# A change to a kernel

A Trainium2 kernel in raw Bass. Each change is traced through the code before it is run; then its result is given, and at the end why.

## The inputs

From the reference program:

~~~python
D_MODEL = 1024
BATCH = 1
SEQ = 256
DEPTH = 2
POOL_WINDOWS = (2, 4, 8, 16)
POOL_WIDTH = 512
POOL_GROUP = POOL_WIDTH // len(POOL_WINDOWS)
N_HEADS = 8
HEAD_DIM = 64
ATTN_WIDTH = N_HEADS * HEAD_DIM
MOBA_BLOCK = 256
MOBA_TOP_K = 3
Q_CHUNK = 64
ROPE_THETA = 10000.0
N_BRANCH = 2
IN_WIDTH = POOL_WIDTH + 3 * ATTN_WIDTH + N_BRANCH * D_MODEL
D_FF = 2816
EPS = 1e-6
NEG = -1e30
GRID_W = 64
NA_HEADS = 8
NA_HEAD_DIM = 64
NA_WIN_ROWS = 8
NA_WIN_COLS = 16
NA_W = NA_HEADS * NA_HEAD_DIM
RET_HEADS = 4
RET_QK_DIM = 128
RET_V_DIM = 256
RET_CHUNK = 128
RET_QK_W = RET_HEADS * RET_QK_DIM
RET_V_W = RET_HEADS * RET_V_DIM
ROPE_BASE = 10000.0
IN_SIZES = (NA_W, NA_W, NA_W, RET_QK_W, RET_QK_W, RET_V_W, RET_V_W, D_MODEL, D_MODEL)
IN_SPLITS = tuple(int(s) for s in np.cumsum(IN_SIZES)[:-1])
D_IN = int(sum(IN_SIZES))
CONV_W = 3
PLE_DIM = 256
LN_EPS = 1e-5
GN_EPS = 1e-6
DEEPNORM_ALPHA = (2.0 * DEPTH) ** 0.25
DEEPNORM_BETA = (8.0 * DEPTH) ** -0.25
def setup_inputs(seed=0):
    out = dict(first_inputs(seed))
    for name, value in second_inputs(seed + 1).items():
        if name != "x":
            out[name + "_2"] = value
    return out
def setup_inputs(seed=0):
    import zlib
    import numpy as np
    out = dict(_drawn_inputs(seed))
    spreads = {}
    factors = {'q_norm': 4.513,
     'k_norm': 4.336,
     'na_rpb_2': 59.161,
     'ret_decay_f_2': 24.512,
     'ret_decay_b_2': 24.624,
     'w_branch_a_2': 2.713,
     'conv_b_2': 8.0}
    for name, (base, spread) in spreads.items():
        noise = np.random.default_rng([zlib.crc32(name.encode()), seed]).standard_normal(out[name].shape)
        drawn = base * np.exp(spread * noise) if base else spread * noise
        out[name] = __import__('jax').numpy.asarray(drawn.astype(out[name].dtype))
    for name, factor in factors.items():
        out[name] = (out[name] * factor).astype(out[name].dtype)
    return out
~~~

## The kernel

This version passes the check below. Parts that the changes do not touch are left out, as marked.

~~~python
from contextlib import ExitStack
import numpy as np
import concourse.bass as bass
from concourse import mybir
F32 = mybir.dt.float32
# ... lines 6 to 12 stand in the diff
DT = D // P
TT = T // P
DEPTH = 2
D_FF = 2816
PAIRS = D_FF // T
HEADS, HEAD_DIM = 8, 64
HALVES = HEADS // 2
WINDOWS = (2, 4, 8, 16)
POOL_EDGE = max(WINDOWS)
RET_HEADS, RET_QK, RET_V = 4, 128, 256
# ... lines 23 to 29 stand in the diff
NEG = -1e30
# ... lines 31 to 36 stand in the diff
MIX1 = 24
MIX2 = 42
CHUNKS = (2 * FFN_CHUNKS + MIX1, MIX2 + FFN_CHUNKS)
USES = tuple(c // SLOTS for c in CHUNKS)
STREAM = DEPTH * sum(CHUNKS)
# ... lines 42 to 44 left out
FT = 2 * D_FF // P
C_G1, C_B1, C_G2, C_B2, C_TAP, C_CONVB = 0, 8, 16, 24, 32, 32 + 3 * FT
# ... lines 47 to 54 stand in the diff
K_WIN = K_DIST + 2 * TT * T
K_EDGE = K_WIN + GRID_W
CONSTS = K_EDGE + len(WINDOWS) * POOL_EDGE
class Signal:
    def __init__(self, sem, hybrid, second=0, setup=0, between=0):
        self.sem = sem
        self.per = (hybrid, second)
        self.before = (setup, setup + DEPTH * hybrid + between)
class Place:
    def __init__(self, kind, layer):
        self.kind, self.layer = kind, layer
    def at(self, signal, n):
        return self.layer * signal.per[self.kind] + (signal.before[self.kind] + n)
# ... lines 68 to 70 left out
    for n, (kind, i) in enumerate((("A", 0), ("B", 0), ("A", 1), ("B", 1), ("D", 0))):
        step(kind, i, c0 + n, 0)
    with eng.Fori(0, PAIRS - 3) as turn:
        for n, (kind, lag) in enumerate((("A", 0), ("B", 0), ("D", 1))):
            step(kind, turn + (2 - lag), c0 + 5 + n, turn)
    for n, (kind, lag) in enumerate((("A", 0), ("B", 0), ("D", 1))):
        step(kind, PAIRS - 1 - lag, c0 + FFN_CHUNKS - 4 + n, 0)
    step("D", PAIRS - 1, c0 + FFN_CHUNKS - 1, 0)
def hybrid_and_neighbourhood_kernel(nc, xT, stream, cols1, cols2, pool_w, pT, rpb, consts, out):
    ctx = ExitStack()
    with ctx:
        def sb(name, shape, dt=F32):
            return ctx.enter_context(nc.sbuf_tensor(name, shape, dt))
        def sem(name):
            return ctx.enter_context(nc.semaphore(name))
        def signal(name, hybrid, second=0, setup=0, between=0):
            return Signal(sem(name), hybrid, second, setup, between)
# ... lines 88 to 91 left out
        in_hi = sb("in_hi", [P, DT, T], F32R)
# ... lines 93 to 101 left out
        konst = sb("konst", [P, CONSTS])
# ... lines 103 to 107 left out
        eps6, eps5, minus_half, floor0 = small[:, 0:1], small[:, 1:2], small[:, 2:3], small[:, 7:8]
        decay = sb("decay", [P, 4, DEPTH * 2 * RET_HEADS])
        ms = sb("ms", [P, TT])
        rs = sb("rs", [P, TT])
        floor = sb("floor", [P, TT])
        qk_var = sb("qk_var", [P, TT, 2 * HEADS])
        qk_rs = sb("qk_rs", [P, TT, 2 * HEADS])
        k_cols = sb("k_cols", [P, TT, 2 * P])
        weigh = sb("weigh", [P, TT, P])
        stat = sb("stat", [P, 2, 8])
        group = sb("group", [P, 2, TT, 12])
# ... lines 119 to 124 stand in the diff
        area3 = sb("area3", [P, DT, T])
        area4 = sb("area4", [P, HEADS * ROW_STEPS * GRID_W])
        area5 = sb("area5", [P, DT, T])
        work = area0
        work_of = (area0, area2, area0, area0)
        qk = area0
# ... lines 131 to 142 left out
        silu_g = area4[:, 0:DT * T].rearrange("p (f t) -> p f t", f=DT)
        ret_qk = area2
        ret_v = area3[:, :, :].rearrange("p f t -> p (f t)").rearrange("p (a n) -> p a n", a=TT)
# ... lines 146 to 151 stand in the diff
        banks = [ctx.enter_context(nc.psum_tensor(f"bank{b}", [P, 2, T], F32)) for b in range(8)]
        rstd_norm, rstd_ln = banks[6][:, 1, :], banks[7][:, 1, :]
        def flat(ap):
            return ap.rearrange("p a t -> p (a t)")
# ... lines 156 to 163 stand in the diff
        later = konst[:, K_DIST:K_DIST + TT * T]
        earlier = konst[:, K_DIST + TT * T:K_DIST + 2 * TT * T]
        window = konst[:, K_WIN:K_WIN + GRID_W]
        edge = konst[:, K_EDGE:CONSTS].rearrange("p (g t) -> p g t", g=len(WINDOWS))
# ... lines 168 to 182 left out
        sq_ready = signal("sq_ready", 3 * HALVES, setup=HALVES)
# ... lines 184 to 204 left out
        mix_evac = signal("mix_evac", 16, 32)
# ... lines 206 to 208 left out
        qk_var_ready = signal("qk_var_ready", 4)
        qk_rs_ready = signal("qk_rs_ready", 4)
# ... lines 211 to 217 stand in the diff
        pool_step = signal("pool_step", 14)
        pool_d = signal("pool_d", len(WINDOWS))
# ... lines 220 to 247 left out
        dist_ready = signal("dist_ready", 0, RET_HEADS)
# ... lines 249 to 259 left out
        ret_hi = signal("ret_hi", 0, RET_HEADS)
# ... lines 261 to 278 left out
        def _(sp):
            sp.dma_start(col1[:, :, :].rearrange("p l c -> p (l c)"), cols1).then_inc(col1_in, 16)
            for j in range(HALVES):
                sp.dma_start(flat(x[:, 2 * j:2 * j + 2, :]), xT[:, j * 2 * T:(j + 1) * 2 * T]).then_inc(x_in[j], 16)
# ... lines 283 to 298 left out
        def _(pool):
# ... lines 300 to 343 left out
            with pool.Fori(0, DEPTH) as layer:
# ... lines 345 to 354 left out
                pool.wait_ge(mix_evac.sem, here.at(mix_evac, 8))
                for k in range(len(WINDOWS)):
# ... lines 357 to 360 left out
                    pool.tensor_tensor(sums[k % 2][:, k:4, back:T], src[:, k:4, back:T], src[:, k:4, 0:T - back],
                                       ALU.add).then_inc(pool_step.sem, 1)
                    pool.tensor_copy(sums[k % 2][:, k:4, 0:back], src[:, k:4, 0:back]).then_inc(pool_step.sem, 1)
                pool.tensor_copy(pool_cur, pool_both[:, bass.ds(layer * (4 * P), 4 * P)]).then_inc(pool_w_ready.sem, 1)
                pool.wait_ge(pool_step.sem, here.at(pool_step, 8))
                for b in range(2):
                    first = sums[b][:, b:4:2, 0:POOL_EDGE]
                    pool.tensor_tensor(first, first, edge[:, b:4:2, :], ALU.mult).then_inc(pool_step.sem, 1)
                pool.wait_ge(pool_step.sem, here.at(pool_step, 10))
                for g in range(len(WINDOWS)):
                    pool.tensor_tensor(sums[g % 2][:, g, :], sums[g % 2][:, g, :],
                                       small[:, 3 + g:4 + g].broadcast_to([P, T]), ALU.mult).then_inc(pool_step.sem, 1)
# ... lines 373 to 379 left out
            def load_tables(l, n):
                pool.dma_start(area4[:, :], rpb[bass.ds(l, 1)].rearrange("a p n -> (a p) n")).then_inc(bias_in, 16)
                pool.dma_start(flat(ple_in[:, :, :]), pT[bass.ds(l, 1)].rearrange("a p n -> (a p) n")
                               ).then_inc(ple_in_sem, 16)
                pool.wait_ge(bias_in, n * 16)
                masks = window.unsqueeze(1).broadcast_to([P, HEADS * ROW_STEPS, GRID_W])
                rows = area4[:, :].rearrange("p (m c) -> p m c", c=GRID_W)
                pool.tensor_tensor(rows, rows, masks, ALU.add).then_inc(bias_ready.sem, 1)
            pool.wait_ge(pool_y.sem, DEPTH)
            load_tables(0, 1)
            with pool.Fori(0, DEPTH) as layer:
# ... lines 391 to 393 left out
                for h in range(RET_HEADS):
                    pool.tensor_tensor(decays[:, h, :], later, cur[:, C_LF + h:C_LF + h + 1].broadcast_to([P, TT * T]),
                                       ALU.mult).then_inc(dist_step.sem, 1)
                    pool.tensor_tensor(backward[:, h, :], earlier, cur[:, C_LB + h:C_LB + h + 1].broadcast_to([P, TT * T]),
                                       ALU.mult).then_inc(dist_step.sem, 1)
                pool.wait_ge(dist_step.sem, here.at(dist_step, 2 * RET_HEADS))
                for h in range(RET_HEADS):
                    pool.tensor_tensor(decays[:, h, :], decays[:, h, :], backward[:, h, :], ALU.add
                                       ).then_inc(dist_ready.sem, 1)
                for n in range(RET_HEADS + 2):
# ... lines 404 to 407 left out
                    if n >= 2:
                        h = n - 2
                        pool.wait_ge(ret_hi.sem, here.at(ret_hi, h + 1))
                        rest(in_lo[:, 2 * h:2 * h + 2, :], silu_g[:, 2 * h:2 * h + 2, :], in_hi[:, 2 * h:2 * h + 2, :]
# ... lines 412 to 414 left out
                merged_lower(here, merged2, br_hi, br_lo)
                pool.wait_ge(ret_ready.sem, here.at(ret_ready, RET_HEADS))
# ... lines 417 to 424 stand in the diff
            def split_hi(s, uses):
                act.wait_ge(raw_full[s], (uses + 1) * 16)
                act.activation(w_hi[:, s, :], raw[:, s, :], ACT.Copy).then_inc(hi_ready[s], 1)
            def chunk_done(here, c, turn=0):
                act.wait_ge(w_used[c % SLOTS], here.uses(c, turn) + 1)
# ... lines 430 to 436 stand in the diff
                for j in pairs:
                    act.wait_ge(x_ready.sem, here.at(x_ready, HALVES * (n - 1) + j + 1))
                    for k in (2 * j, 2 * j + 1):
                        act.activation(br_hi[:, k, :], x[:, k, :], ACT.Copy, scale=gains[:, k:k + 1]).then_inc(xg_hi.sem, 1)
                    if n:
                        squares(n, j)
            def norm_mean(here, n):
                act.wait_ge(ss_ready.sem, here.at(ss_ready, n + 1))
                if n == 1:
                    act.activation(floor[:, :], banks[6][:, 0, 0:TT], ACT.Identity, bias=floor0, scale=HEAD_DIM * EPS)
                act.activation(ms[:, :], banks[6][:, 0, 0:TT], ACT.Identity, bias=eps6).then_inc(ms_ready.sem, 1)
            def norm_upper(here, n):
                for k in range(DT):
                    act.wait_ge(xnf_ready.sem, here.at(xnf_ready, DT * n + k + 1))
                    act.activation(in_hi[:, k, :], work_of[n][:, k, :], ACT.Copy).then_inc(xn_hi.sem, 1)
            def hidden_upper(here, n, place=hid_hi):
                act.wait_ge(prod_ready.sem, here.at(prod_ready, n + 1))
                act.activation(place[:, 0:2, :], hidden, ACT.Copy).then_inc(hid_hi_ready.sem, 1)
            def ffn(here, c0, f):
                final = c0 + FFN_CHUNKS - 1
                def step(kind, i, c, turn):
                    if c != final:
                        chunk_done(here, c, turn)
                    if c == c0:
                        norm_mean(here, 2 * f)
                        act.activation(glu_a, banks[4][:, :, :], ACT.Copy).then_inc(gate_out.sem, 1)
# ... lines 463 to 473 left out
                    if kind == "D" and c < final - 1:
# ... lines 475 to 478 left out
            def softmax_exp(here, h, keys, scale):
                act.wait_ge(nmax_ready.sem, here.at(nmax_ready, h + 1))
                b = h % 2
                for a in range(TT):
                    part = soft[:, b, a, 0:keys[a]]
# ... lines 484 to 489 stand in the diff
                    act.wait_ge(pv_done.sem, here.at(pv_done, h - 1))
                n = sum(keys)
                act.activation(flat(softT[:, h % 2, :, :])[:, 0:n], flat(banks[6][:, :, :])[:, 0:n], ACT.Copy
                               ).then_inc(pT_ready.sem, 1)
            def attention_out(here, j):
                act.wait_ge(pv_done.sem, here.at(pv_done, 2 * j + 2))
                act.activation(att_hi[:, j, :], banks[7][:, j % 2, :], ACT.Copy).then_inc(att_hi_ready.sem, 1)
# ... lines 497 to 506 left out
            with act.Fori(0, DEPTH) as layer:
# ... lines 508 to 512 left out
                for m in range(MIX1):
                    c = FFN_CHUNKS + m
                    chunk_done(here, c)
                    bank = banks[4 + m % 2]
                    if m == 0:
                        norm_mean(here, 1)
                    if m < 4:
                        col = C_Q if m < 2 else C_K
                        act.activation(qk[:, 2 * m:2 * m + 2, :], bank[:, :, :], ACT.Copy, scale=cur[:, col:col + 1]
                                       ).then_inc(mix_evac.sem, 1)
                        if m >= 2:
                            act.wait_ge(qk_ms.sem, here.at(qk_ms, m - 1))
                        act.activation(qk_sq[:, m % 2, :], flat(bank[:, :, :]), ACT.Square).then_inc(qk_sq_ready.sem, 1)
                    elif m < 6:
                        act.activation(v_tok[:, :, (m - 4) * T:(m - 3) * T], bank[:, :, :], ACT.Copy
                                       ).then_inc(mix_evac.sem, 1)
                    elif m < 8:
                        act.activation(u[:, 2 * (m - 6):2 * (m - 5), :], bank[:, :, :], ACT.Copy).then_inc(mix_evac.sem, 1)
                    elif m < 16:
                        branch, j = (m - 8) // HALVES, (m - 8) % HALVES
                        for a in range(2):
                            f = 2 * j + a
# ... lines 535 to 540 stand in the diff
                    if 1 <= m < 5:
                        p = m - 1
# ... lines 543 to 550 stand in the diff
                        for g in range(4):
                            act.activation(br_hi[:, g, :], banks[g // 2][:, g % 2, :], ACT.Copy,
                                           scale=cur[:, C_SCALE + g:C_SCALE + g + 1]).then_inc(pool_hi.sem, 1)
                    if 0 <= m - 8 < HEADS:
                        weights_out(here, m - 8, CAUSAL_KEYS)
                    if m >= 10 and m % 2 == 0 and (m - 10) // 2 < HALVES:
                        attention_out(here, (m - 10) // 2)
                    if 0 <= m - 7 < HEADS:
                        softmax_exp(here, m - 7, CAUSAL_KEYS, lambda a: qk_rs[:, a, m - 7:m - 6])
# ... lines 560 to 568 left out
                    if m in (15, 16):
                        gates = gates1[m - 15]
                        act.wait_ge(mix_evac.sem, here.at(mix_evac, 12 + 4 * (m - 15)))
                        act.activation(gates[:, :, :], gates[:, :, :], ACT.Sigmoid).then_inc(sig_ready.sem, 1)
                    if m in (3, 4):
                        p = m - 1
                        act.wait_ge(qk_rs_ready.sem, here.at(qk_rs_ready, p + 1))
                        if m == 4:
                            act.wait_ge(k_spread.sem, here.at(k_spread, 1))
# ... lines 578 to 588 left out
            act.activation(steps[1], steps[0], ACT.Exp, scale=-1.0).then_inc(decay_scal, 1)
            act.wait_ge(decay_scal, 2)
            act.activation(steps[2], steps[1], ACT.Ln, bias=1.0).then_inc(decay_scal, 1)
            with act.Fori(0, DEPTH) as layer:
# ... lines 593 to 595 left out
                def layer_norm(n, col_b, spare=lambda: None):
                    act.wait_ge(var_ready.sem, here.at(var_ready, n + 1))
                    act.activation(ms[:, :], banks[7][:, 0, 0:TT], ACT.Identity, bias=eps5).then_inc(ln_var.sem, 1)
                    spare()
                    for k in range(DT):
# ... lines 601 to 603 left out
                        act.activation(br_hi[:, k, :], work[:, k, :], ACT.Identity,
                                       bias=cur[:, col_b + k:col_b + k + 1]).then_inc(xs_hi.sem, 1)
                def centred_squares(n):
                    for k in range(DT):
                        act.wait_ge(c_ready.sem, here.at(c_ready, DT * n + k + 1))
                        act.activation(work[:, k, :], x[:, k, :], ACT.Square).then_inc(c_sq.sem, 1)
                for m in range(MIX2):
                    chunk_done(here, m)
                    bank = banks[4 + m % 2]
                    if m < 4:
                        act.activation(qk[:, 2 * m:2 * m + 2, :], bank[:, :, :], ACT.Copy,
                                       scale=HEAD_DIM ** -0.5 if m < 2 else 1.0).then_inc(mix_evac.sem, 1)
                    elif m < 6:
# ... lines 617 to 624 stand in the diff
                        act.activation(ret_v[:, :, (m - 10) * T:(m - 9) * T], bank[:, :, :], ACT.Copy
                                       ).then_inc(mix_evac.sem, 1)
                    elif m < 18:
                        if m == 14:
                            act.wait_ge(max_ready.sem, here.at(max_ready, HEADS))
                        act.activation(silu_g[:, 2 * (m - 14):2 * (m - 13), :], bank[:, :, :], ACT.Silu
                                       ).then_inc(mix_evac.sem, 1)
                    elif m < 22 or 24 <= m < 28:
# ... lines 633 to 635 left out
                        act.activation(gates2[:, 2 * j:2 * j + 2, :], bank[:, :, :], ACT.Sigmoid).then_inc(mix_evac.sem, 1)
                    elif m >= 38:
# ... lines 638 to 640 left out
                        act.activation(ple_gate[:, j % 2, :], flat(bank[:, :, :]), ACT.Sigmoid).then_inc(mix_evac.sem, 1)
                    if 4 <= m < 4 + RET_HEADS:
                        h = m - 4
                        act.wait_ge(dist_ready.sem, here.at(dist_ready, h + 1))
# ... lines 645 to 650 left out
                        softmax_exp(here, m - 5, ALL_KEYS, lambda a: 1.0)
                    if 0 <= m - 18 < RET_HEADS:
# ... lines 653 to 659 stand in the diff
                    if 28 <= m < 31:
                        split_after(here, m)
# ... lines 662 to 668 left out
                    elif m == 36:
                        def ple_first():
                            for a in range(2):
                                e = act.activation(ple_out[:, 2 * a:2 * a + 2, :], banks[4 + a][:, :, :], ACT.Copy)
                            e.then_inc(mix_evac.sem, 1)
                            split_after(here, m)
                        layer_norm(0, C_B1, ple_first)
                    elif m == 37:
                        for a in range(2):
                            e = act.activation(ple_out[:, 4 + 2 * a:6 + 2 * a, :], banks[2 + a][:, :, :], ACT.Copy)
                        e.then_inc(mix_evac.sem, 1)
# ... lines 680 to 682 left out
                def step(kind, i, c, turn):
# ... lines 684 to 686 left out
                    if kind == "A":
                        for a in range(2):
                            mid = cur[:, bass.ds(i * 2 + (C_TAP + FT + a), 1)]
                            add = cur[:, bass.ds(i * 2 + (C_CONVB + a), 1)]
                            e = act.activation(glu_a[:, a, :], banks[4][:, a, :], ACT.Identity, bias=add, scale=mid)
                        e.then_inc(gate_act.sem, 1)
                    if kind == "B":
                        for a in range(2):
                            mid = cur[:, bass.ds(i * 2 + (C_TAP + FT + FT // 2 + a), 1)]
                            add = cur[:, bass.ds(i * 2 + (C_CONVB + FT // 2 + a), 1)]
# ... lines 697 to 717 left out
        def _(dve):
# ... lines 719 to 743 left out
            def ffn(here, c0, f, gains, n_next, next_gains):
                final = c0 + FFN_CHUNKS - 1
                def step(kind, i, c, turn):
                    if c != final:
                        chunk_done(here, c, turn)
                    if c == c0:
# ... lines 750 to 752 left out
                        dve.tensor_tensor(glu_a, glu_a, factor, ALU.mult).then_inc(gate_scaled.sem, 1)
                        norm(here, 2 * f, gains)
                        dve.wait_ge(gate_act.sem, here.at(gate_act, f * PAIRS + 1))
                        dve.tensor_tensor(glu_a, glu_a, factor, ALU.mult).then_inc(gate_scaled.sem, 1)
                        split_after(here, c, turn)
                        return
                    if kind == "B":
# ... lines 760 to 764 left out
                        dve.tensor_tensor(hidden, glu_a, banks[5][:, :, :], ALU.mult).then_inc(prod_ready.sem, 1)
# ... lines 766 to 773 left out
                    elif c == final:
                        for j in range(HALVES):
# ... lines 776 to 779 left out
                            two = x[:, 2 * j:2 * j + 2, :]
                            dve.scalar_tensor_tensor(out=two, in0=banks[j][:, :, :], scalar=0.5, in1=two, op0=ALU.mult,
                                                     op1=ALU.add).then_inc(x_ready.sem, 1)
# ... lines 783 to 787 left out
            def softmax_scores(here, h, keys, added, scale=None):
# ... lines 789 to 798 left out
                low, top = stat[:, b, 2:4], stat[:, b, 0:2]
# ... lines 800 to 804 left out
            def softmax_weights(here, h):
# ... lines 806 to 811 left out
                dve.tensor_tensor(weigh[:, :, :], ident.unsqueeze(1).broadcast_to([P, TT, P]),
                                  stat[:, b, 6:8].unsqueeze(2).broadcast_to([P, TT, P]), ALU.mult
                                  ).then_inc(weigh_ready.sem, 1)
# ... lines 815 to 827 stand in the diff
                dve.tensor_copy(gain1[:, :], col1[:, bass.ds(l, 1), C_FFN1:C_FFN1 + DT].rearrange("p a c -> p (a c)")
                                ).then_inc(gain_ready.sem, 1)
# ... lines 830 to 838 left out
            with dve.Fori(0, DEPTH) as layer:
# ... lines 840 to 848 left out
                for m in range(MIX1):
# ... lines 850 to 855 left out
                    if 0 <= m - 7 < HEADS:
                        softmax_scores(here, m - 7, CAUSAL_KEYS, lambda a: causal[:, a, 0:CAUSAL_KEYS[a]],
                                       qk_rs[:, :, m - 7])
# ... lines 859 to 871 stand in the diff
                            e = dve.scalar_tensor_tensor(out=br_lo[:, g, :], in0=banks[g // 2][:, g % 2, :],
                                                         scalar=cur[:, C_SCALE + g:C_SCALE + g + 1],
                                                         in1=br_hi[:, g, :].bitcast(F32), op0=ALU.mult, op1=ALU.subtract)
# ... lines 875 to 902 left out
                    if m >= 20:
                        j = m - 20
                        two = x[:, 2 * j:2 * j + 2, :]
                        dve.tensor_tensor(two, two, banks[j][:, :, :], ALU.add).then_inc(x_ready.sem, 1)
# ... lines 907 to 924 left out
            with dve.Fori(0, DEPTH) as layer:
# ... lines 926 to 935 left out
                def layer_norm(n, col):
                    dve.wait_ge(ln_rstd.sem, here.at(ln_rstd, n + 1))
                    for k in range(DT):
                        dve.scalar_tensor_tensor(out=work[:, k, :], in0=x[:, k, :], scalar=cur[:, col + k:col + k + 1],
                                                 in1=rstd_ln, op0=ALU.mult, op1=ALU.mult).then_inc(ln_scaled.sem, 1)
                for m in range(MIX2):
                    chunk_done(here, m)
                    if 0 <= m - 5 < HEADS:
                        def near(a, h=m - 5):
                            r = (h * ROW_STEPS + (TT - 1 - a) * (P // GRID_W)) * GRID_W
                            return area4[:, r:r + T]
                        if m == 5:
# ... lines 948 to 957 stand in the diff
                        dve.wait_ge(decay_ready.sem, here.at(decay_ready, h + 1))
                        if h >= 2:
                            dve.wait_ge(ret_pv.sem, here.at(ret_pv, h - 1))
                        dve.scalar_tensor_tensor(out=flat(softT[:, h % 2, :, :]), in0=flat(banks[2 + h % 2][:, :, :]),
                                                 scalar=RET_QK ** -0.5, in1=decays[:, h, :], op0=ALU.mult, op1=ALU.mult
                                                 ).then_inc(ret_p.sem, 1)
                    if 0 <= m - 18 < RET_HEADS:
# ... lines 965 to 967 left out
                        dve.tensor_tensor(gated, gated, banks[6][:, :, :], ALU.mult).then_inc(ret_y.sem, 1)
# ... lines 969 to 989 left out
                    if m in (22, 23):
                        for a in range(2):
                            f = 4 * (m - 22) + 2 * a
                            if a == 0:
                                dve.wait_ge(mix_evac.sem, here.at(mix_evac, 22))
# ... lines 995 to 997 left out
                    if 28 <= m < 32:
# ... lines 999 to 1001 left out
                        dve.wait_ge(mix_evac.sem, here.at(mix_evac, 26))
                        dve.tensor_tensor(part, part, banks[j % 2][:, :, :], ALU.mult).then_inc(branch_evac.sem, 1)
# ... lines 1004 to 1006 left out
                    if 32 <= m < 36:
                        two = x[:, 2 * (m - 32):2 * (m - 31), :]
                        dve.scalar_tensor_tensor(out=two, in0=two, scalar=ALPHA, in1=banks[m - 32][:, :, :], op0=ALU.mult,
                                                 op1=ALU.add).then_inc(z_ready.sem, 1)
                    if m >= 38:
                        j = m - 38
                        two = ple_out[:, 2 * j:2 * j + 2, :]
                        dve.wait_ge(mix_evac.sem, here.at(mix_evac, 29 + j))
                        dve.tensor_tensor(flat(two), flat(two), ple_gate[:, j % 2, :], ALU.mult).then_inc(ple_mul.sem, 1)
                        dve.wait_ge(ple_mul.sem, here.at(ple_mul, j + 1))
                        dve.scalar_tensor_tensor(out=x[:, 2 * j:2 * j + 2, :], in0=x[:, 2 * j:2 * j + 2, :], scalar=ALPHA,
                                                 in1=two, op0=ALU.mult, op1=ALU.add).then_inc(base_ready.sem, 1)
# ... lines 1019 to 1042 left out
                def step(kind, i, c, turn):
# ... lines 1044 to 1065 left out
                    elif final:
                        dve.wait_ge(base_ready.sem, here.at(base_ready, 4))
                        for j in range(HALVES):
# ... lines 1069 to 1072 left out
                            two = x[:, 2 * j:2 * j + 2, :]
# ... lines 1074 to 1084 left out
        def _(pe):
# ... lines 1086 to 1109 left out
            def two(bank):
# ... lines 1111 to 1158 left out
            def scores(here, h, keys, q_ready):
                q_ready()
                rows = slice(HEAD_DIM * (h % 2), HEAD_DIM * (h % 2 + 1))
                for a in range(TT):
                    e = pe.matmul(banks[2 + h % 2][:, a, 0:keys[a]], qk[rows, h // 2, a * P:(a + 1) * P],
                                  qk[rows, HALVES + h // 2, 0:keys[a]], start=True, stop=True, skip_group_check=True)
                e.then_inc(scored.sem, 1)
            def turn_weights(here, h, keys):
# ... lines 1167 to 1169 left out
                turned = flat(banks[6][:, :, :])
# ... lines 1171 to 1193 left out
            with pe.Fori(0, DEPTH) as layer:
# ... lines 1195 to 1224 left out
                for m in range(MIX1):
                    c = FFN_CHUNKS + m
                    bank = banks[4 + m % 2]
                    take(here, c)
                    if 2 <= m < 16:
                        pe.wait_ge(mix_evac.sem, here.at(mix_evac, m - 1))
                    elif m == 16:
                        pe.wait_ge(pool_ready.sem, here.at(pool_ready, 1))
                    elif m == 18:
                        pe.wait_ge(mix_evac.sem, here.at(mix_evac, 16))
# ... lines 1235 to 1246 left out
                    elif m == 20:
                        features(c, two(banks[m - 20]), in_hi, in_lo, DT, k_first=lambda k: pe.wait_ge(
# ... lines 1249 to 1264 left out
                    if m in (4, 5):
                        p = m - 2
                        pe.wait_ge(k_cols_ready.sem, here.at(k_cols_ready, p - 1))
# ... lines 1268 to 1283 stand in the diff
                        for g in range(4):
                            e = pe.matmul(banks[g // 2][:, g % 2, :], pool_cur[:, g * P:(g + 1) * P], sums[g % 2][:, g, :],
# ... lines 1286 to 1292 stand in the diff
                        weigh_values(here, m - 9, CAUSAL_KEYS)
                ffn(here, FFN_CHUNKS + MIX1, 1, norm_start(2, FFN_CHUNKS + MIX1), in_hi, in_lo, gate_act, prod_ready)
            with pe.Fori(0, DEPTH) as layer:
                here = Place(1, layer)
# ... lines 1297 to 1320 left out
                for m in range(MIX2):
                    bank = banks[4 + m % 2]
                    take(here, m)
                    if 2 <= m < 22:
                        pe.wait_ge(mix_evac.sem, here.at(mix_evac, m - 1))
                    elif m == 22:
                        pe.wait_ge(ret_o.sem, here.at(ret_o, RET_HEADS))
                    elif m in (24, 25):
                        pe.wait_ge(mix_evac.sem, here.at(mix_evac, m - 3))
# ... lines 1330 to 1332 left out
                    elif m in (26, 27):
                        pe.wait_ge(mix_evac.sem, here.at(mix_evac, m - 3))
                    elif m in (30, 31, 32):
                        pe.wait_ge(branch_evac.sem, here.at(branch_evac, m - 27))
                    elif m == 36:
                        pe.wait_ge(mix_evac.sem, here.at(mix_evac, 26))
                        pe.wait_ge(ple_split.sem, here.at(ple_split, 1))
                    elif m in (38, 39):
                        pe.wait_ge(mix_evac.sem, here.at(mix_evac, 27))
                    elif m in (40, 41):
                        pe.wait_ge(mix_evac.sem, here.at(mix_evac, m - 11))
# ... lines 1344 to 1354 left out
                    elif 32 <= m < 36:
                        features(m, two(banks[m - 32]), br_hi, br_lo, DT, k_first=None if m > 32 else lambda k: pe.wait_ge(
# ... lines 1357 to 1359 left out
                    elif m in (36, 37):
                        at = 4 if m == 36 else 2
                        outs = two(banks[at]) + two(banks[at + 1])
# ... lines 1363 to 1366 left out
                            features(m, outs, ple_hi, ple_lo, 2, k_first=lambda k: ln_factor(0) if k == 1 else None)
                    elif m == 38:
# ... lines 1369 to 1381 stand in the diff
                        turn_weights(here, m - 6, ALL_KEYS)
                    if 0 <= m - 7 < HEADS:
                        weigh_values(here, m - 7, ALL_KEYS)
                    if 0 <= m - 15 < RET_HEADS:
                        h = m - 15
                        pe.wait_ge(qk_ready.sem, here.at(qk_ready, 4))
# ... lines 1388 to 1413 left out
                def up_start(c):
                    if c < MIX2 + 2:
                        pe.wait_ge(mix_evac.sem, here.at(mix_evac, 31 + c - MIX2))
# ... lines 1417 to 1423 left out
def _constants():
    f32 = np.float32
    k = np.zeros((P, CONSTS), f32)
    k[:, K_IDENT:K_IDENT + P] = np.eye(P)
    k[:, K_MEAN:K_MEAN + P] = 1.0 / D
# ... lines 1429 to 1437 stand in the diff
        else:
# ... lines 1439 to 1445 stand in the diff
        dist = np.arange(T)[None, :] - query
        k[:, K_DIST + a * T:K_DIST + (a + 1) * T] = np.maximum(dist, 0)
        k[:, K_DIST + (TT + a) * T:K_DIST + (TT + a + 1) * T] = np.minimum(dist, 0)
    col = p % GRID_W
    start = np.clip(col - NA_COLS // 2, 0, GRID_W - NA_COLS)[:, None]
    key = np.arange(GRID_W)[None, :]
    k[:, K_WIN:K_WIN + GRID_W] = np.where((key >= start) & (key < start + NA_COLS), 0.0, NEG)
    for g, w in enumerate(WINDOWS):
        n = np.arange(POOL_EDGE)
# ... lines 1455 to 1464 left out
        at = i * T + (D_FF if kind == "B" else 0)
# ... lines 1466 to 1472 left out
def _stream(a):
# ... lines 1474 to 1482 left out
    for l in range(DEPTH):
# ... lines 1484 to 1488 left out
        for i in range(2):
            half = np.zeros((P, CHUNK), np.float32)
# ... lines 1491 to 1501 left out
def kernel(**inputs):
# ... lines 1503 to 1509 left out
    cols2 = np.concatenate([np.concatenate(
        [_col(a[n][l]) for n in ("ln1_g_2", "ln1_b_2", "ln2_g_2", "ln2_b_2")]
        + [_col(a["conv_w_2"][l][tap]) for tap in range(3)] + [_col(a["conv_b_2"][l])]
        + [np.tile(a[n][l][None, :], (P, 1)) for n in ("ret_decay_f_2", "ret_decay_b_2")], axis=1)
# ... lines 1514 to 1536 left out
~~~

## The check

Each version is built for the chip and then run in the instruction-level simulator with its race detector on. The run must end, and the outputs must be finite and agree with the reference within bounds. A version can fail by a data race, a semaphore race, a deadlock, NaN or inf, wrong values, a read of memory that it has not written, or a refusal by the build. The simulator fills memory that was never written with NaN and refuses most reads of bytes that still belong to an earlier tile. The race detector takes semaphore waits and drains, with what follows from them, as order. Queue order serves between TensorE's matmuls and transposes, except in the row-tile case below; on another engine it does not order a compute instruction's write after an earlier compute instruction's read, whatever the distance. It also counts as data races, when nothing orders them, two engines on one PSUM bank and 32-partition quadrant, reads included; two matmuls from different row tiles of one tiling mode into one bank and quadrant; and two Pool instructions in which different Q7 cores both read or both write the same 16 partitions, the cores being counted from each operand's start partition. A wait on an engine's compute instruction covers its earlier compute instructions. Most reads of SBUF or PSUM bytes last written under another tensor's name are refused, padding included.

## Change 1, to the kernel above

~~~diff
--- before.py
+++ after.py
@@ -6,7 +6,6 @@
 F32R = mybir.dt.float32r
 ACT = mybir.ActivationFunctionType
 ALU = mybir.AluOpType
-AX_X = mybir.AxisListType.X
 P = 128
 T = 256
 D = 1024
@@ -23,7 +22,6 @@
 GRID_W, NA_ROWS, NA_COLS = 64, 8, 16
 GRID_ROWS = T // GRID_W
 ROW_STEPS = GRID_ROWS + P // GRID_W
-PLE = 256
 ROPE_BASE = 10000.0
 EPS, LN_EPS, GN_EPS = 1e-6, 1e-5, 1e-6
 ALPHA = (2.0 * DEPTH) ** 0.25
@@ -31,6 +29,7 @@
 LOWEST = float(np.finfo(np.float32).min)
 CAUSAL_KEYS = tuple((a + 1) * P for a in range(TT))
 ALL_KEYS = (T,) * TT
+TURN = (HEAD_DIM // 2, RET_QK // 2)
 SLOTS = 3
 CHUNK = 2048
 FFN_CHUNKS = 3 * PAIRS
@@ -47,8 +46,8 @@
 C_LF = C_CONVB + FT
 C_LB = C_LF + RET_HEADS
 COLS2 = C_LB + RET_HEADS
-K_IDENT, K_MEAN, K_HEAD, K_ROT1, K_ROT2 = 0, P, 2 * P, 3 * P, 4 * P
-K_COS1 = 5 * P
+K_IDENT, K_MEAN, K_HEAD = 0, P, 2 * P
+K_COS1 = 3 * P
 K_SIN1, K_COS2, K_SIN2 = K_COS1 + T, K_COS1 + 2 * T, K_COS1 + 3 * T
 K_CAUSAL = K_COS1 + 4 * T
 K_DIST = K_CAUSAL + TT * T
@@ -119,6 +118,7 @@
         soft = sb("soft", [P, 2, TT, T])
         softT = sb("softT", [P, 2, TT, T])
         ple_in = sb("ple_in", [P, 2, T])
+        ret_turn2 = sb("ret_turn2", [P, 2, T])
         area0 = sb("area0", [P, DT, T])
         area1 = sb("area1", [P, TT, 2 * T])
         area2 = sb("area2", [P, DT, T])
@@ -146,6 +146,7 @@
         ret_turn = ret_v[:, :, 3 * T:4 * T]
         ple_out = area3
         ple_gate = area1
+        turned_places = ((softT[:, 0, :, :], softT[:, 1, :, :]), (ret_turn, ret_turn2[:, :, :]))
         backward = area3[:, :, :].rearrange("p (h m) t -> p h (m t)", h=RET_HEADS)
         z_pairs = area5[:, 0:2, :]
         decays = area5[:, :, :].rearrange("p (h m) t -> p h (m t)", h=RET_HEADS)
@@ -156,8 +157,6 @@
         ident = konst[:, K_IDENT:K_IDENT + P]
         mean_of = konst[:, K_MEAN:K_MEAN + P]
         head_mean = konst[:, K_HEAD:K_HEAD + P:HEAD_DIM]
-        rot1 = konst[:, K_ROT1:K_ROT1 + P]
-        rot2 = konst[:, K_ROT2:K_ROT2 + P]
         def table(k):
             return konst[:, k:k + T].unsqueeze(1).broadcast_to([P, 2, T])
         causal = konst[:, K_CAUSAL:K_CAUSAL + TT * T].rearrange("p (a t) -> p a t", a=TT)
@@ -211,7 +210,7 @@
         k_cols_ready = signal("k_cols_ready", 2)
         k_spread = signal("k_spread", 2)
         k_normed = signal("k_normed", 2)
-        qk_rot = signal("qk_rot", 4, 4)
+        qk_turned = [signal(f"qk_turned{b}", *(2 * 16 * P // half for half in TURN)) for b in range(2)]
         qk_sin = signal("qk_sin", 4, 4)
         qk_cos = signal("qk_cos", 4, 4)
         qk_ready = signal("qk_ready", 4, 4)
@@ -417,8 +416,8 @@
                 pool.wait_ge(ple_split.sem, here.at(ple_split, 1))
                 layer_norm(here, 0)
                 with pool.If(layer < DEPTH - 1):
-                    load_tables(nc.s_assert_within(layer + 1, 1, DEPTH - 1, skip_runtime_bounds_check_because="the If bounds it"),
-                                layer + 2)
+                    following = nc.s_assert_within(layer + 1, 1, DEPTH - 1, skip_runtime_bounds_check_because="the If bounds it")
+                    load_tables(following, layer + 2)
                 layer_norm(here, 1)
         @block.scalar
         def _(act):
@@ -430,7 +429,8 @@
             def split_after(here, c, turn=0):
                 split_hi(c % SLOTS, here.uses(c, turn) + 1)
             def squares(n, j):
-                act.activation(work_of[n][:, 2 * j:2 * j + 2, :], x[:, 2 * j:2 * j + 2, :], ACT.Square).then_inc(sq_ready.sem, 1)
+                act.activation(work_of[n][:, 2 * j:2 * j + 2, :], x[:, 2 * j:2 * j + 2, :], ACT.Square
+                               ).then_inc(sq_ready.sem, 1)
             def norm_input(here, n, gains, pairs):
                 if n in (0, 3):
                     act.wait_ge(gain_ready.sem, here.at(gain_ready, n // 3))
@@ -484,6 +484,13 @@
                     e = act.activation(part, part, ACT.Exp, bias=stat[:, b, 2 + a:3 + a], scale=scale(a),
                                        accum_out=stat[:, b, 4 + a:5 + a])
                 e.then_inc(exp_ready.sem, 1)
+            def turn_halves(here, n, two):
+                half, place = TURN[here.kind], turned_places[here.kind][n % 2]
+                if n >= 2:
+                    act.wait_ge(qk_ready.sem, here.at(qk_ready, n - 1))
+                for at in range(0, P, half):
+                    other = at + half if at // half % 2 == 0 else at - half
+                    act.dma_start(place[at:at + half], two[other:other + half]).then_inc(qk_turned[n % 2].sem, 16)
             def weights_out(here, h, keys):
                 act.wait_ge(p_turned.sem, here.at(p_turned, h + 1))
                 if h >= 2:
@@ -535,6 +542,10 @@
                             col = C_GATE + DT * branch + f
                             e = act.activation(gates1[branch][:, f, :], bank[:, a, :], ACT.Identity, bias=cur[:, col:col + 1])
                         e.then_inc(mix_evac.sem, 1)
+                    if m in (0, 1, 4, 5):
+                        p = m if m < 2 else m - 2
+                        act.wait_ge(mix_evac.sem, here.at(mix_evac, p + 1))
+                        turn_halves(here, p, qk[:, 2 * p:2 * p + 2, :])
                     if m == 0:
                         split_after(here, c)
                         norm_upper(here, 1)
@@ -543,8 +554,9 @@
                         act.wait_ge(qk_ms.sem, here.at(qk_ms, m))
                         for a in range(TT):
                             at = a * 2 * HEADS + 4 * p
+                            least, scale = (floor[:, a:a + 1], float(HEAD_DIM)) if p < 2 else (eps6, 1.0)
                             e = act.activation(qk_var[:, a, 4 * p:4 * p + 4], banks[0][:, 0, at:at + 4], ACT.Identity,
-                                               bias=floor[:, a:a + 1] if p < 2 else eps6, scale=float(HEAD_DIM) if p < 2 else 1.0)
+                                               bias=least, scale=scale)
                         e.then_inc(qk_var_ready.sem, 1)
                     if m == 10:
                         act.wait_ge(pool_y.sem, here.at(pool_y, 1))
@@ -617,8 +629,12 @@
                         act.activation(v_tok[:, :, (m - 4) * T:(m - 3) * T], bank[:, :, :], ACT.Copy
                                        ).then_inc(mix_evac.sem, 1)
                     elif m < 10:
-                        act.activation(ret_qk[:, 2 * (m - 6):2 * (m - 5), :], bank[:, :, :], ACT.Copy
-                                       ).then_inc(mix_evac.sem, 1)
+                        two = ret_qk[:, 2 * (m - 6):2 * (m - 5), :]
+                        act.activation(two, bank[:, :, :], ACT.Copy).then_inc(mix_evac.sem, 1)
+                        if m == 6:
+                            act.wait_ge(dist_ready.sem, here.at(dist_ready, RET_HEADS))
+                        act.wait_ge(mix_evac.sem, here.at(mix_evac, m + 1))
+                        turn_halves(here, m - 6, two)
                     elif m < 14:
                         if m == 13:
                             act.wait_ge(qk_ready.sem, here.at(qk_ready, 4))
@@ -653,7 +669,8 @@
                         h = m - 18
                         split_after(here, m)
                         act.wait_ge(ret_y.sem, here.at(ret_y, h + 1))
-                        act.activation(in_hi[:, 2 * h:2 * h + 2, :], silu_g[:, 2 * h:2 * h + 2, :], ACT.Copy).then_inc(ret_hi.sem, 1)
+                        act.activation(in_hi[:, 2 * h:2 * h + 2, :], silu_g[:, 2 * h:2 * h + 2, :], ACT.Copy
+                                       ).then_inc(ret_hi.sem, 1)
                     if m == 24:
                         act.wait_ge(ple_in_sem, (layer + 1) * 16)
                         act.activation(ple_hi[:, :, :], ple_in[:, :, :], ACT.Copy).then_inc(ple_split_hi.sem, 1)
@@ -815,13 +832,15 @@
             def attention_lower(here, j):
                 dve.wait_ge(att_hi_ready.sem, here.at(att_hi_ready, j + 1))
                 rest(att_lo[:, j, :], banks[7][:, j % 2, :], att_hi[:, j, :]).then_inc(att_ready.sem, 1)
-            def turn_pairs(here, n, two, turned, cos, sin, bank):
-                dve.wait_ge(qk_rot.sem, here.at(qk_rot, n + 1))
-                dve.tensor_tensor(turned[:, :, :], bank[:, :, :], table(sin), ALU.mult).then_inc(qk_sin.sem, 1)
+            def turn_pairs(here, n, two, cos, sin):
+                turned = turned_places[here.kind][n % 2]
+                arrived = qk_turned[n % 2]
+                dve.wait_ge(arrived.sem, here.at(arrived, (n // 2 + 1) * 16 * P // TURN[here.kind]))
+                dve.tensor_tensor(turned, turned, table(sin), ALU.mult).then_inc(qk_sin.sem, 1)
                 dve.tensor_tensor(two, two, table(cos), ALU.mult).then_inc(qk_cos.sem, 1)
                 dve.wait_ge(qk_sin.sem, here.at(qk_sin, n + 1))
                 dve.wait_ge(qk_cos.sem, here.at(qk_cos, n + 1))
-                dve.tensor_tensor(two, two, turned[:, :, :], ALU.add).then_inc(qk_ready.sem, 1)
+                dve.tensor_tensor(two, two, turned, ALU.add).then_inc(qk_ready.sem, 1)
             dve.sem_inc(xs_hi.sem, DT)
             dve.sem_inc(xs_ready.sem, DT)
             def next_gains(l):
@@ -859,13 +878,13 @@
                     if m == 3:
                         dve.wait_ge(konst_in, 16)
                     if 3 <= m < 7:
-                        turn_pairs(here, m - 3, qk[:, 2 * (m - 3):2 * (m - 2), :], softT[:, 0, :, :], K_COS1, K_SIN1,
-                                   banks[1])
-                    if m in (4, 5):
-                        p = m - 2
+                        p = m - 3
                         two = qk[:, 2 * p:2 * p + 2, :]
-                        dve.wait_ge(k_spread.sem, here.at(k_spread, p - 1))
-                        dve.tensor_tensor(two, two, banks[p][:, :, :], ALU.mult).then_inc(k_normed.sem, 1)
+                        turn_pairs(here, p, two, K_COS1, K_SIN1)
+                        if p >= 2:
+                            dve.wait_ge(qk_ready.sem, here.at(qk_ready, p + 1))
+                            dve.wait_ge(k_spread.sem, here.at(k_spread, p - 1))
+                            dve.tensor_tensor(two, two, banks[p][:, :, :], ALU.mult).then_inc(k_normed.sem, 1)
                     if m == 10:
                         dve.wait_ge(pool_hi.sem, here.at(pool_hi, 4))
                         for g in range(4):
@@ -948,10 +967,7 @@
                             dve.wait_ge(bias_ready.sem, here.at(bias_ready, 1))
                         softmax_scores(here, m - 5, ALL_KEYS, near)
                     if 7 <= m < 11:
-                        if m == 7:
-                            dve.wait_ge(dist_ready.sem, here.at(dist_ready, RET_HEADS))
-                        turn_pairs(here, m - 7, ret_qk[:, 2 * (m - 7):2 * (m - 6), :], ret_turn, K_COS2, K_SIN2,
-                                   banks[(m - 7) % 2])
+                        turn_pairs(here, m - 7, ret_qk[:, 2 * (m - 7):2 * (m - 6), :], K_COS2, K_SIN2)
                     if 0 <= m - 15 < RET_HEADS:
                         h = m - 15
                         dve.wait_ge(ret_scored.sem, here.at(ret_scored, h + 1))
@@ -1268,16 +1284,6 @@
                         for f in range(2):
                             e = spread(banks[p][:, f, :], lambda a: k_cols[:, a, f * P:(f + 1) * P])
                         e.then_inc(k_spread.sem, 1)
-                    if 3 <= m < 7:
-                        p = m - 3
-                        if p < 2:
-                            pe.wait_ge(mix_evac.sem, here.at(mix_evac, p + 1))
-                        else:
-                            pe.wait_ge(k_normed.sem, here.at(k_normed, p - 1))
-                        if p >= 1:
-                            pe.wait_ge(qk_ready.sem, here.at(qk_ready, p))
-                        pe.matmul(flat(banks[1][:, :, :]), rot1, flat(qk[:, 2 * p:2 * p + 2, :]), start=True, stop=True
-                                  ).then_inc(qk_rot.sem, 1)
                     if m == 10:
                         pe.wait_ge(pool_d.sem, here.at(pool_d, 4))
                         pe.wait_ge(pool_w_ready.sem, here.at(pool_w_ready, 1))
@@ -1286,7 +1292,7 @@
                                           start=True, stop=True, skip_group_check=True)
                         e.then_inc(pool_y.sem, 1)
                     if 0 <= m - 7 < HEADS:
-                        scores(here, m - 7, CAUSAL_KEYS, lambda: pe.wait_ge(qk_ready.sem, here.at(qk_ready, 4)))
+                        scores(here, m - 7, CAUSAL_KEYS, lambda: pe.wait_ge(k_normed.sem, here.at(k_normed, 2)))
                     if 0 <= m - 8 < HEADS:
                         turn_weights(here, m - 8, CAUSAL_KEYS)
                     if 0 <= m - 9 < HEADS:
@@ -1369,13 +1375,6 @@
                         features(m, two(bank), br_hi, br_lo, DT, k_first=settled(0))
                     else:
                         features(m, two(bank), br_hi, br_lo, DT)
-                    if 7 <= m < 11:
-                        p = m - 7
-                        pe.wait_ge(mix_evac.sem, here.at(mix_evac, 7 + p))
-                        if p >= 2:
-                            pe.wait_ge(qk_ready.sem, here.at(qk_ready, p - 1))
-                        pe.matmul(flat(banks[p % 2][:, :, :]), rot2, flat(ret_qk[:, 2 * p:2 * p + 2, :]), start=True,
-                                  stop=True).then_inc(qk_rot.sem, 1)
                     if 0 <= m - 5 < HEADS:
                         scores(here, m - 5, ALL_KEYS, lambda: pe.wait_ge(mix_evac.sem, here.at(mix_evac, 4)))
                     if 0 <= m - 6 < HEADS:
@@ -1429,9 +1428,8 @@
     p = np.arange(P)
     k[:, K_HEAD:K_HEAD + P] = (p[:, None] // HEAD_DIM == p[None, :] // HEAD_DIM) / HEAD_DIM
     t = np.arange(T, dtype=f32)
-    for half, rot, cos, sin in ((HEAD_DIM // 2, K_ROT1, K_COS1, K_SIN1), (RET_QK // 2, K_ROT2, K_COS2, K_SIN2)):
+    for half, cos, sin in ((TURN[0], K_COS1, K_SIN1), (TURN[1], K_COS2, K_SIN2)):
         low = p % (2 * half) < half
-        k[np.where(low, p + half, p - half), rot + p] = np.where(low, -1.0, 1.0)
         j = np.arange(half, dtype=f32)
         if half == HEAD_DIM // 2:
             inv = (f32(1.0) / (f32(ROPE_BASE) ** (j * f32(2.0 / HEAD_DIM)))).astype(f32)
@@ -1439,7 +1437,7 @@
             inv = (f32(ROPE_BASE) ** (-j / f32(half))).astype(f32)
         angle = (t[None, :] * inv[p % half][:, None]).astype(f32).astype(np.float64)
         k[:, cos:cos + T] = np.cos(angle)
-        k[:, sin:sin + T] = np.sin(angle)
+        k[:, sin:sin + T] = np.sin(angle) * np.where(low, -1.0, 1.0)[:, None]
     for a in range(TT):
         query = a * P + p[:, None]
         k[:, K_CAUSAL + a * T:K_CAUSAL + (a + 1) * T] = np.where(np.arange(T)[None, :] <= query, 0.0, NEG)
~~~

### Trace

1. The hunks in the diff's order.
- `AX_X` and `PLE` go; `TURN = (32, 64)` arrives.
- `K_ROT1/K_ROT2` go, and `K_COS1` moves from 5P to 3P.
- New SBUF tensor `ret_turn2` [P,2,T] (2 KiB); new `turned_places` over `softT[:,0]`, `softT[:,1]`, `ret_turn`, `ret_turn2`.
- `rot1/rot2` go; semaphore `qk_rot` becomes two semaphores `qk_turned[b]`.
- Pool: the `s_assert_within` value gets a name.
- Scalar: `squares` is rewrapped; new `turn_halves` issues DMAs; calls at m in (0,1,4,5) and at m 6..9; `qk_var` operands are renamed.
- Vector: `turn_pairs` waits on DMAs; k's normalisation moves after the turn; the `dist_ready` wait at m=7 goes.
- Tensor: both rotation matmuls go; hybrid scores wait for `k_normed` 2.
- Constants: rotation entries go, and the sign moves into the sine.

2. Names and offsets. `TURN` stands after `HEAD_DIM` and `RET_QK`, so it is defined. `K_HEAD` ends at 3P, where `K_COS1` begins; the later offsets derive from `K_COS1`. No printed line uses `AX_X`, `PLE`, `rot1`, `rot2` or `qk_rot` any more. The unprinted lines decide the rest.

3. Space. `ret_turn2` adds 2 KiB per partition and `konst` loses 2·128·4 = 1 KiB, for a net 1 KiB. The total cannot be formed, because several allocations are left out.

4. Is the rotation the same map? The old matrix gave out[p] = -x[p+half] for low p, and +x[p-half] otherwise. Now at half=32 the copies are 0←32, 32←0, 64←96 and 96←64; at half=64 they are 0←64 and 64←0. The sine is multiplied by `np.where(low, -1.0, 1.0)[:, None]`, a [P,1] against [P,T]. The products are identical, so this closes.

5. Does k's normalisation commute with the turn? `banks[p]` holds a factor for each head and token; the turn mixes rows p and p±32 inside one 64-row head. The gain `C_K` is still applied at the evacuation. The factor therefore comes out of the sum.

6. DMA operands. Source and destination are F32 SBUF slices [32,2,256] or [64,2,256]. Each partition range is dim 0 only and the later steps stay inside the row. `ret_turn` has row step 1024 elements inside area3's 2048. The Scalar queue may issue plain SBUF copies; no cast or PSUM is involved.

7. Counts. The hybrid layer sends 4 DMAs per turn, 64 in all; each `qk_turned[b]` gets two turns, 128. The signal has per-layer value 2·16·128/32 = 128. The second kind has 2 DMAs, 32 per turn and 64 per layer, equal to 2·16·128/64. Vector waits for (n//2+1)·64 or ·32: n=0 gives 64, n=2 gives 128. For layer 1 of the second kind, n=3: base 2·128 + 64, plus 64 = 384, the full count again.

8. Can a later turn's increments satisfy an earlier wait? The Trainium skill (DMA page) warns about transfers in flight sharing a semaphore. Here the DMAs of one turn share it, and Vector waits for their complete sum. Turn n+2 is issued only after `act.wait_ge(qk_ready.sem, here.at(qk_ready, n - 1))` with n now the later turn: turn 2 waits for 1, turn 3 for 2. Vector raises `qk_ready` after its arrival wait. Across layers, `k_normed` → scores → softmax brings the order to Scalar; in the second kind `m == 13` waits for `qk_ready` 4. No ambiguity is left.

9. Does a DMA read completed data? Same-engine issue alone would not suffice. In the hybrid, m=0 waits `mix_evac` 1, m=1 waits 2, m=4 (p=2) waits 3, m=5 waits 4. Those are the four qk evacuations. In the second kind m=6 waits 7 and m=9 waits 10. Vector first writes `two` in the cosine multiply, after the arrival wait, so the DMA has finished reading it.

10. Who still holds softT when turn 0 or 1 writes it? In layer 1, the old readers are the value matmuls of layer 0. `attention_out(3)` at m=16 made Scalar wait `pv_done` 8, which also covers Scalar's own softT writes through `pT_ready`. Turn 2 reuses slot 0 after `qk_ready` 1, whose add was the last reader. After that, `weights_out(0)` at m=8 waits `p_turned`, which follows scores, which wait `k_normed` 2, which follows Vector's wait for `qk_ready` 4. The views `qk_sq`, `glu_a` and `hidden` are defined in left-out lines. If `hidden` shared softT, the m=0 chunk follows the final FFN product, so it would still be ordered. Whether `qk_sq` shares softT cannot be read here; its [P,2,2T] indexing would fit other areas as well.

11. Is area3 free when `ret_turn` is written? `backward` covers area3 and Pool reads it until the fourth `dist_ready`. Scalar at m=6 now waits `dist_ready` RET_HEADS before turn 0, in place of Vector's removed wait. Pool raises all four without a printed wait between them, so no cycle forms. Turn 2 reuses `ret_turn` after `qk_ready` 1. The `ret_v` evacuations at m=10..12 write columns 0..3T, outside it; m=13 writes 3T..4T after `qk_ready` 4. `ret_turn2` is written wholly by its two DMAs before Vector reads it, and is rewritten in the next layer after that same m=13 wait.

12. Vector in the hybrid. At m=5, turn 2 adds into `two`; `wait_ge(qk_ready, 3)` follows, then `k_spread` 1, then the multiply. At m=6 it is 4 and 2. Scores at m=7 read q and k after `k_normed` 2. That also releases banks 2 and 3, which Vector reads as the factor and the scores overwrite.

13. Deadlock in the hybrid? Scalar m=4 waits `qk_ready` 1 from Vector m=3, which needs the DMAs of Scalar m=0. Scalar m=5 waits 2 from Vector m=4, whose `qk_turned[1]` came at Scalar m=1. Printed k factors: `k_cols` for p=2 at Scalar m=3, `k_spread` 1 at Tensor m=4, `k_cols` for p=3 at Scalar m=4, `k_spread` 2 at Tensor m=5. Vector needs them only at m=5 and 6. No backward edge.

14. Deadlock in the second kind? Scalar m=8 waits Vector m=7. Vector m=7 first does `softmax_scores` for h=2, from Tensor scores at m=7, which need `mix_evac` 6. Scalar m=9 waits Vector m=8, with scores h=3 needing `mix_evac` 7. Tensor's value matmul for h=0 at m=7 needs the softT copy of head 0. All of these come from Scalar trips at or before the preceding one; `weights_out`'s exact trip is left out but pairs with `turn_weights(m-6)`.

15. Bank side effects. The removed matmuls used bank 1 in the hybrid and banks 0 and 1 in the second kind. Pool projection at m=10 writes banks 0 and 1. Bank 0's last Scalar read (`qk_var`, p=3) precedes `qk_rs_ready` 4, then `k_cols_ready` 2, which Tensor waits for at m=5. Bank 1 has no reader newer than the FFN's residual add. Vector's `konst` reads still follow `konst_in` at m=3.

16. Weighing. No fault was found. The riskiest new access is the DMA into area3 at second-kind m=6; `act.wait_ge(dist_ready.sem, here.at(dist_ready, RET_HEADS))` closes it. Next is reuse of softT, closed by `pv_done` 8 and `k_normed` 2. What remains open is unprinted: the `qk_sq` view, uses of removed names and the space total. The forecast is that the version passes.

Verdict before the run: it passes the check (chance of passing: 80 in 100).

### Result

The version passed the check.

## Why change 1 passed

A near version failed with a semaphore race:

~~~text
SemaphoreRace: DVE (I-2269) waits for semaphore $160 qk_turned >= 64, which can be met by Activation (I-791) (incremented it to 16), Activation (I-792) (incremented it to 32), Activation (I-793) (incremented it to 48), Activation (I-794) (incremented it to 64) and also by Activation (I-839) (incremented it to 80), Activation (I-840) (incremented it to 96), Activation (I-841) (incremented it to 112), Activation (I-842) (incremented it to 128): on hardware the wait may pass after either.
~~~

From that version to this one:

~~~diff
--- before.py
+++ after.py
@@ -211,5 +211,5 @@
         k_spread = signal("k_spread", 2)
         k_normed = signal("k_normed", 2)
-        qk_turned = signal("qk_turned", *(4 * 16 * P // half for half in TURN))
+        qk_turned = [signal(f"qk_turned{b}", *(2 * 16 * P // half for half in TURN)) for b in range(2)]
         qk_sin = signal("qk_sin", 4, 4)
         qk_cos = signal("qk_cos", 4, 4)
@@ -491,5 +491,5 @@
                 for at in range(0, P, half):
                     other = at + half if at // half % 2 == 0 else at - half
-                    act.dma_start(place[at:at + half], two[other:other + half]).then_inc(qk_turned.sem, 16)
+                    act.dma_start(place[at:at + half], two[other:other + half]).then_inc(qk_turned[n % 2].sem, 16)
             def weights_out(here, h, keys):
                 act.wait_ge(p_turned.sem, here.at(p_turned, h + 1))
@@ -835,5 +835,6 @@
             def turn_pairs(here, n, two, cos, sin):
                 turned = turned_places[here.kind][n % 2]
-                dve.wait_ge(qk_turned.sem, here.at(qk_turned, (n + 1) * 16 * P // TURN[here.kind]))
+                arrived = qk_turned[n % 2]
+                dve.wait_ge(arrived.sem, here.at(arrived, (n // 2 + 1) * 16 * P // TURN[here.kind]))
                 dve.tensor_tensor(turned, turned, table(sin), ALU.mult).then_inc(qk_sin.sem, 1)
                 dve.tensor_tensor(two, two, table(cos), ALU.mult).then_inc(qk_cos.sem, 1)
~~~

The likeliest break was the arrival wait in `turn_pairs`. Turn 1 is issued with no wait for turn 0's arrival: `turn_halves` waits for `qk_ready` only `if n >= 2`. Both can therefore be in flight.

In the near version both raised one semaphore. The message shows this: the wait for 64 could be met by I-791 to I-794, which are four DMAs of 16, or by I-839 to I-842, which raise it to 128. By issue order these are likely turns 0 and 1 of the first kind.

Here `.then_inc(qk_turned[n % 2].sem, 16)` gives each turn in flight its own semaphore. Turn n+2 reuses one only after `act.wait_ge(qk_ready.sem, here.at(qk_ready, n - 1))`: turn 2 needs `qk_ready` 1, and turn 3 needs 2. Vector raises those after its arrival waits. Each wait asks for every increment issued so far on its semaphore: 64 then 128 in a hybrid layer, 32 then 64 in the second kind, above the layer's base.

The deciding rule is in the Trainium skill's DMA page: completions of two DMAs in flight on one semaphore can mix, so each slot in flight needs its own. The message agrees. The four DMAs of one turn may share one, because the wait takes their whole sum. The chip was not run.

The trace in hindsight. The forecast was right. Step 8 decided it: it asked whether a later turn's increments could meet an earlier wait and closed that with the `qk_ready` wait, while step 7's counts (64, 128, 32, 384) recount correctly. Step 8 did not spell out that turns 0 and 1 overlap and need the two semaphores, though step 1 named them. Steps 2, 3, 10 and 14 leaned on left-out lines; the pass settles the removed names, the space and, in the simulator, the `qk_sq` view and the trip of `weights_out`.

To carry over. When a matmul is replaced by DMAs on alternating buffers, check which turns can be in flight together, that each has its own semaphore unless the wait takes their whole sum, and that a semaphore is reused only in order after the wait for its earlier full count, or after the increments that this wait counted.
